# A change to a kernel

A Trainium2 kernel in Tile for eight cores. Each change is traced through the code before it is run; then its result is given, and at the end why.

## The inputs

From the reference program:

~~~python
D_MODEL = 1024
BATCH = 1
SEQ = 1024
DEPTH = 2
HEAD_DIM = 64
N_A_LAYERS = DEPTH // 2
N_B_LAYERS = DEPTH - N_A_LAYERS
MEM_LEN = 256
MEM_HEADS = 4
MEM_W = MEM_HEADS * HEAD_DIM
CONV_W = D_MODEL - MEM_W
CONV_K = 31
NSA_HEADS = (D_MODEL - MEM_W) // HEAD_DIM
NSA_W = NSA_HEADS * HEAD_DIM
NSA_KV_GROUPS = 2
HEADS_PER_GROUP = NSA_HEADS // NSA_KV_GROUPS
CMP_L = 32
CMP_STRIDE = 16
CMP_HID = 256
SEL_L = 64
N_SEL = 16
WIN = 512
Q_BLOCK = 128
D_FF = 4 * D_MODEL
KV_W = 6 * NSA_KV_GROUPS * HEAD_DIM
A_IN_W = 2 * CONV_W + MEM_W
B_IN_W = NSA_W + MEM_W + 3 * NSA_HEADS
kernel_name = 'yoco_conformer_nsa_hybrid'
~~~

The reference program's inputs, by name, type and shape, before any split over the cores:

~~~text
x: bfloat16 [1, 1024, 1024]
mem: bfloat16 [1, 256, 1024]
norm_mix_g: bfloat16 [2, 1024]
norm_mlp_g: bfloat16 [2, 1024]
mem_norm_g: bfloat16 [1024]
w_mem_kv: bfloat16 [2, 1024, 512]
mem_q_norm_g: bfloat16 [2, 64]
mem_k_norm_g: bfloat16 [2, 64]
w_out: bfloat16 [2, 1024, 1024]
w_mlp_in: bfloat16 [2, 1024, 4096]
w_mlp_out: bfloat16 [2, 4096, 1024]
a_w_in: bfloat16 [1, 1024, 1792]
a_b_glu: bfloat16 [1, 1536]
a_dw: bfloat16 [1, 31, 768]
a_dw_b: bfloat16 [1, 768]
a_ln_g: bfloat16 [1, 768]
a_ln_b: bfloat16 [1, 768]
b_w_in: bfloat16 [1, 1024, 1060]
b_gate_b: bfloat16 [1, 36]
b_q_norm_g: bfloat16 [1, 64]
kv_norm_g: bfloat16 [1024]
w_kv: bfloat16 [1024, 768]
k_norm_g: bfloat16 [3, 64]
cmp_pe_k: bfloat16 [32, 64]
cmp_pe_v: bfloat16 [32, 64]
cmp_w1_k: bfloat16 [2048, 256]
cmp_w2_k: bfloat16 [256, 64]
cmp_w1_v: bfloat16 [2048, 256]
cmp_w2_v: bfloat16 [256, 64]
~~~

## The kernel

This version passes the check below. Parts that the changes do not touch are left out, as marked.

~~~python
import numpy as np
import ml_dtypes
from concourse import mybir
import concourse.bass as bass
F32 = mybir.dt.float32
BF = mybir.dt.bfloat16
F16 = mybir.dt.float16
I32 = mybir.dt.int32
AF = mybir.ActivationFunctionType
ALU = mybir.AluOpType
AX = mybir.AxisListType
ALL = [list(range(8))]
NEG = -1.0e30
PAD = -60000.0
def input_shard_spec():
    return {}
def _tables():
    bf = ml_dtypes.bfloat16
    q = np.arange(128)
    causal = np.where(q[None, :] <= q[:, None], 0.0, NEG)
    far = np.where(q[None, :] > q[:, None], 0.0, NEG)
    n = np.arange(64)
    t = np.arange(1024)
    cm = np.where((n[None, :] * 16 + 31 <= t[:, None]) & (n[None, :] < 63), 0.0, NEG)
    cm = cm.reshape(8, 128, 64)
# ... lines 26 to 42 left out
def kernel(tc, ins, outs):
    nc = tc.nc
    V, S, G, T = nc.vector, nc.scalar, nc.gpsimd, nc.tensor
# ... lines 46 to 53 left out
    with es:
        cp = es.enter_context(tc.sbuf_pool(name="cp", bufs=1))
        wk = es.enter_context(tc.sbuf_pool(name="wk", bufs=1))
        pp = es.enter_context(tc.psum_pool(name="pp", bufs=1))
        def big(shape=(128, 2, 512), dt=F32, name="pbig"):
            return pp.tile(list(shape), dt, tag="big", bufs=2, name=name)
        def small(shape=(128, 512), dt=F32, name="psm"):
            return pp.tile(list(shape), dt, tag="sm", bufs=3, name=name)
        def outp(shape=(128, 6, 65), dt=F32, name="po"):
            return pp.tile(list(shape), dt, tag="po", bufs=1, name=name)
        def slot(shape, dt, name):
            return cp.tile(list(shape), dt, tag="r8", bufs=13, name=name)
        def ring(shape, name):
            return slot(shape, BF, name)
        pid = nc.sync.partition_id()
        E = mybir.EngineType
        es.enter_context(tc.manual_schedule(engines={E.PE, E.Activation, E.DVE, E.Pool, E.SP}))
        def drain(*gens):
            for g in gens:
                for _ in g:
                    pass
        def weave(main, side, rate):
            acc = 0.0
            for _ in main:
                acc += rate
                while acc >= 1.0:
                    acc -= 1.0
                    next(side, None)
        x = ins["x"]
        dma = nc.sync.dma_start
        dw_rows = wk.tile([31, 768], BF, tag="q16", name="dw_rows")
        dma(out=dw_rows[:], in_=ins["a_dw"][0, :, :])
        cb = cp.tile([128, 128 * 6], BF, name="cb")
# ... lines 87 to 91 left out
        hb = cp.tile([128, 384], F16, name="hb")
        dma(out=hb[:], in_=d_h[:, :])
        id16, ones16, par16 = hb[:, 0:128], hb[:, 128:256], hb[:, 256:384]
        xm = cp.tile([128, 1024], BF, tag="xm", name="xm")
        dma(out=xm[:], in_=x[0, bass.ds(pid * 128, 128), :])
        xh = cp.tile([32, 1024], BF, tag="mixT", name="xh")
        dma(out=xh[:], in_=x[0, bass.ds((pid * 128 + 992) % 1024, 32), :])
        gb = {}
        def load_g(name, ap):
            t = cp.tile([128, 1024], BF, tag="gb", bufs=2, name="g_" + name)
            dma(out=t[:], in_=ap.partition_broadcast(128))
            gb[name] = t
        load_g("mix0", ins["norm_mix_g"][0, :])
        pv_rows = cp.tile([30, 128], BF, name="pv_rows")
# ... lines 106 to 112 left out
        fl = cp.tile([128, 8], F32, name="fl")
        dma(out=fl[:], in_=d_fl[bass.ds(pid, 1), :, :].rearrange("o p f -> (o p) f"))
        dwb = wk.tile([1, 768], BF, tag="ctmp", bufs=1, name="dwb")
        dma(out=dwb[:], in_=ins["a_dw_b"][0:1, :])
        a_w = ins["a_w_in"][0, :, :].rearrange("(k p) n -> p k n", p=128)
        g_rows = cp.tile([34, 128], BF, name="g_rows")
# ... lines 119 to 123 left out
        k_rows = cp.tile([4, 64], BF, name="k_rows")
# ... lines 125 to 128 left out
        awq = cp.tile([128, 8, 256], BF, tag="r4", bufs=3, name="awq")
        dma(out=awq[:], in_=a_w[:, :, 1536:1792])
        memx = cp.tile([128, 2, 1024], BF, tag="r4", bufs=3, name="memx")
        dma(out=memx[:], in_=ins["mem"][0, :, :].rearrange("(a p) d -> p a d", p=128))
        load_g("mem", ins["mem_norm_g"][:])
        gh = cp.tile([128, 2, 64], BF, name="gh")
# ... lines 135 to 137 left out
        def load_wmk(l):
            w = slot([128, 8, 512], BF, f"wmk{l}")
            dma(out=w[:], in_=ins["w_mem_kv"][l, :, :].rearrange("(k p) n -> p k n", p=128))
            wmk.append(w)
# ... lines 142 to 149 left out
        def touch(w):
            if gate[0] is not None:
                G.tensor_copy(w[0:1, 0, 0:1], gate[0])
        def load_wout(l):
            v = ins["w_out"][l, :, :].rearrange("(k p) n -> p k n", p=128)
            us = []
            for i in range(2):
                w = ring([128, 4, 1024], f"wo{l}_{i}")
                if i == 0:
                    touch(w)
                dma(out=w[:], in_=v[:, 4 * i : 4 * i + 4, :])
                us.append(w)
            return us
# ... lines 163 to 177 left out
        mhalf = cp.tile([128, 1], F32, name="mhalf")
        V.memset(mhalf[:], -0.5)
        minus1 = cp.tile([128, 1], F32, name="minus1")
        V.memset(minus1[:], -1.0)
        def rsqrt(dst, src, eps):
            p, n = src.shape
            ve = wk.tile([128, 16], F32, tag="ve", bufs=2, name="ve")
            V.tensor_scalar(out=ve[0:p, 0:n], in0=src, scalar1=eps, scalar2=None, op0=ALU.add)
            G.tensor_tensor(out=dst, in0=ve[0:p, 0:n], in1=mhalf[0:p, :].to_broadcast([p, n]), op=ALU.pow)
        def sumsq(src, dst):
            p, n = src.shape
            jk = wk.tile([128, 1024], BF, tag="junk", bufs=2, name="jk")
            S.activation(jk[0:p, 0:n], src, AF.Square, scale=0.03125, accum_out=dst)
        def rms_of(ss):
            rs = wk.tile([128, 1], F32, tag="rs", bufs=4, name="rs")
            rsqrt(rs[0 : ss.shape[0], :], ss, 1e-6)
            return rs
        def sum_tile(n=1):
            return wk.tile([128, 4], F32, tag="ss", bufs=4, name="ss")
        def norm_split(src, rs, g, low, between=None):
            h32 = cp.tile([128, 1024], F32, tag="xres", bufs=2, name="h32")
            V.scalar_tensor_tensor(out=h32[:], in0=src, scalar=rs[:, :], in1=g[:, :], op0=ALU.mult, op1=ALU.mult)
            hi = wk.tile([128, 1024], F16, tag="h16", bufs=2, name="hi")
            S.copy(hi[:], h32[:])
            if between is not None:
                next(between)
            lo = wk.tile([128, 1024], F16, tag="junk", bufs=2, name="lo")
            low.tensor_tensor(out=lo[:], in0=h32[:], in1=hi[:], op=ALU.subtract)
            return hi, lo
        def headnorm(src3, nh, gap, out3, out_lo=None, sq=None, split=False):
            fold = len(src3.shape) == 4
            view = (lambda t: t.rearrange("p (a b) d -> p a b d", a=src3.shape[1])) if fold else (lambda t: t)
            if sq is None:
                sq = wk.tile([128, 4, 64], F32, tag="hsq", bufs=2, name="hsq")
            S.activation(view(sq[:, 0:nh, :]), src3, AF.Square, scale=0.125)
            ss = wk.tile([128, 16], F32, tag="hss", bufs=2, name="hss")
            V.tensor_reduce(out=ss[:, 0:nh], in_=sq[:, 0:nh, :], axis=AX.X, op=ALU.add)
            rs = wk.tile([128, 16], F32, tag="hrs", bufs=3, name="hrs")
            if split:
                yield
            rsqrt(rs[:, 0:nh], ss[:, 0:nh], 1e-6)
            yield
            rb = rs[:, 0:nh].unsqueeze(2).to_broadcast([128, nh, 64])
            if gap is None and out_lo is None:
                V.tensor_tensor(out=(out3 if len(out3.shape) == len(src3.shape) else view(out3)), in0=src3, in1=view(rb), op=ALU.mult)
                yield
                return
            tmp = wk.tile([128, 4, 64], F32, tag="htmp", bufs=2, name="htmp")
            V.tensor_tensor(out=tmp[:, 0:nh, :], in0=src3, in1=rb, op=ALU.mult)
            if gap is not None:
                gbc = gap.unsqueeze(1).to_broadcast([128, nh, 64])
                dst = out3 if out_lo is None else tmp[:, 0:nh, :]
                V.tensor_tensor(out=dst, in0=tmp[:, 0:nh, :], in1=gbc, op=ALU.mult)
            if out_lo is not None:
                V.tensor_copy(out3, tmp[:, 0:nh, :])
                V.tensor_tensor(out=out_lo, in0=tmp[:, 0:nh, :], in1=out3, op=ALU.subtract)
            yield
        def normed(xin, rs):
            xn = wk.tile([128, 1024], F16, tag="h16", bufs=2, name="xn")
            V.tensor_scalar(out=xn[:, 0:512], in0=xin[:, 0:512], scalar1=rs[:], scalar2=None, op0=ALU.mult)
            S.activation(xn[:, 512:1024], xin[:, 512:1024], AF.Copy, scale=rs[:])
            pts = []
            for b in range(2):
                pt = small([128, 4, 128], F16, "ptn")
                for k in range(4):
                    T.transpose(pt[:, k, :], xn[:, (4 * b + k) * 128 : (4 * b + k + 1) * 128], id16)
                pts.append(pt)
            return pts
        def with_gain(pts, dst, gc):
            V.tensor_tensor(out=dst[:, 0:4, :], in0=pts[0][:], in1=gc[:, 0:4].unsqueeze(2).to_broadcast([128, 4, 128]), op=ALU.mult)
            for k in range(4):
                S.activation(dst[:, 4 + k, :], pts[1][:, k, :], AF.Copy, scale=gc[:, 4 + k : 5 + k])
        def transpose8(h, p):
            pt = small([128, 8, 128], F16, "ptr")
            for k in range(8):
                T.transpose(pt[:, k, 0:p], h[0:p, k * 128 : (k + 1) * 128], id16[0:p, 0:p])
            return pt
        def warm(n):
            pw = big((128, 2, 512), F32, "pw")
            for _ in range(n):
                T.matmul(pw[:, 0, :], idb, cb[:, 0:512], start=True, stop=True, skip_group_check=True)
        km0 = cp.tile([128, 4, 256], F16, tag="km", name="km0")
        vm0 = cp.tile([128, 2, 4, 65], F16, tag="vm", name="vm0")
        kd0 = cp.tile([128, 4, 256], F16, tag="km0", name="kd0")
        qth = cp.tile([128, 4, 128], F16, tag="qtm", name="qth")
# ... lines 263 to 269 left out
        dwT = cp.tile([128, 6, 31], F32, name="dwT")
# ... lines 271 to 297 left out
        h_h = wk.tile([128, 1024], F16, tag="h16", bufs=2, name="h_h")
        V.scalar_tensor_tensor(out=h_h[0:32, :], in0=xh[:], scalar=rs_h[0:32, :], in1=gb["mix0"][0:32, :], op0=ALU.mult, op1=ALU.mult)
        hT = cp.tile([128, 8, 160], F16, tag="hTt", bufs=2, name="hT")
        hTl = cp.tile([128, 8, 128], F16, tag="hTt", bufs=2, name="hTl")
# ... lines 302 to 315 left out
        pv = cp.tile([128, 30], F32, name="pv")
        V.tensor_copy(pv[:], pvt[:, 0:30])
        gT = cp.tile([128, 4, 8], F32, name="gT")
        V.tensor_copy(gT[:].rearrange("p a b -> p (a b)"), pvt[:, 32:64])
        gk = cp.tile([128, 6], F32, name="gk")
# ... lines 321 to 325 left out
        bgh = cp.tile([128, 6], F32, name="bgh")
        V.tensor_scalar(out=bgh[:], in0=pv[:, 6:12], scalar1=0.5, scalar2=None, op0=ALU.mult)
        lnp = cp.tile([128, 12], F32, name="lnp")
        V.tensor_scalar(out=lnp[:], in0=pv[:, 18:30], scalar1=0.5, scalar2=None, op0=ALU.mult)
        mixT = cp.tile([128, 8, 128], F16, tag="mixT", name="mixT0")
        gm = cp.tile([128, 1, 64], F32, name="gm")
        V.tensor_tensor(out=gm[:], in0=gh[:, 0:1, :], in1=gh[:, 1:2, :], op=ALU.mult)
        V.tensor_scalar(out=gm[:], in0=gm[:], scalar1=0.125, scalar2=None, op0=ALU.mult)
        vT = cp.tile([128, 6, 160], F16, tag="v2", name="vT")
        pcv = big((128, 2, 512), F32, "pcv")
        pcf = pcv[:].rearrange("p a b -> p (a b)")
        bst = wk.tile([128, 3, 6], F32, tag="bst", name="bst")
        def proj(j):
            ub = small([128, 2, 160], F32, "ub")
            for b in range(2):
                for k in range(8):
                    T.matmul(ub[:, b, :], aw[j // 2][:, k, b, (j % 2) * 128 : (j % 2 + 1) * 128], hT[:, k, :], start=(b == 0 and k == 0), stop=(k == 7), skip_group_check=True)
            ua = wk.tile([128, 160], F16, tag="ua", bufs=2, name="ua")
            S.activation(ua[:], ub[:, 0, :], AF.Identity, bias=pv[:, j : j + 1])
            th = wk.tile([128, 160], F32, tag="th", bufs=2, name="th")
            S.activation(th[:], ub[:, 1, :], AF.Tanh, bias=bgh[:, j : j + 1], scale=0.5)
            V.scalar_tensor_tensor(out=vT[:, j, :], in0=th[:], scalar=1.0, in1=ua[:], op0=ALU.add, op1=ALU.mult)
            V.tensor_scalar(out=vT[:, j, 0:32], in0=vT[:, j, 0:32], scalar1=fl[:, 0:1], scalar2=None, op0=ALU.mult)
        def conv(j):
            for k in range(31):
                T.matmul(pcf[:, j * 128 : (j + 1) * 128], vT[:, j, 2 + k : 130 + k], dgs[j][:, k, :], start=False, stop=(k == 30 and j in (3, 5)), skip_group_check=True)
            if j % 2 == 1:
                V.bn_stats(out=bst[:, j // 2, :], in_=pcf[:, (j - 1) * 128 : (j + 1) * 128])
        qts = [None, None]
        def mem_query():
            qm0 = wk.tile([128, 4, 2, 64], F16, tag="qm0", name="qm0")
# ... lines 357 to 364 left out
            qts[0] = qt0 = cp.tile([128, 4, 128], F16, name="qt0")
# ... lines 366 to 369 left out
        memT = cp.tile([128, 8, 256], F16, tag="r4", bufs=3, name="memT")
        memTl = cp.tile([128, 8, 256], F16, tag="r4", bufs=3, name="memTl")
# ... lines 372 to 399 left out
        wkvB = cp.tile([128, 8, 256], BF, tag="r4", bufs=3, name="wkvB")
        wbs = [slot([128, 8, 512], BF, f"wb{i}") for i in range(2)]
        wbg = cp.tile([128, 8, 36], BF, name="wbg")
# ... lines 403 to 407 left out
        gateb = cp.tile([128, 36], BF, name="gateb")
        dma(out=gateb[:], in_=ins["b_gate_b"][0, :].partition_broadcast(128))
        pc_t = cp.tile([128, 192], BF, name="pc_t")
        dma(out=pc_t[:], in_=d_pc[bass.ds(pid, 1), :, :].rearrange("o p f -> (o p) f"))
        load_wmk(1)
        w1, w2 = [], []
        for nm_ in ("k", "v"):
# ... lines 415 to 417 left out
            w = cp.tile([128, 2, 64], BF, name="w2" + nm_)
            dma(out=w[:], in_=ins["cmp_w2_" + nm_][:, :].rearrange("(k p) n -> p k n", p=128))
            w2.append(w)
        pe_rows = cp.tile([16, 2, 128], BF, name="pe_rows")
# ... lines 422 to 424 left out
        def mem_kv0():
            knd = {}
            def first(a):
                pm = small([128, 512], F32, "pm")
                asl = slice(a * 128, (a + 1) * 128)
                for k in range(8):
                    T.matmul(pm[:], memT[:, k, asl], wmk[0][:, k, :], start=(k == 0), stop=False, skip_group_check=True)
                for k in range(8):
                    T.matmul(pm[:, 0:256], memTl[:, k, asl], wmk[0][:, k, 0:256], start=False, stop=(k == 7), skip_group_check=True)
                kn = wk.tile([128, 4, 3, 64], F16, tag="kn0", bufs=1, name="kn0")
                hn = headnorm(pm[:, 0:256].rearrange("p (h d) -> p h d", h=4), 4, gm[:, 0, :], kn[:, :, 0, :], kn[:, :, 2, :])
                next(hn)
                S.copy(vm0[:, a, :, 0:64], pm[:, 256:512].rearrange("p (h d) -> p h d", h=4))
                knd[a] = (kn, hn)
            def second(a):
                kn, hn = knd[a]
                drain(hn)
                V.tensor_copy(kn[:, :, 1, :], kn[:, :, 0, :])
            def third(a):
                kn = knd[a][0]
                asl = slice(a * 128, (a + 1) * 128)
                pk = small([128, 2, 4, 128], F16, "pk")
                for h in range(4):
                    T.transpose(pk[:, 0, h, :], kn[:, h, 0:2, :].rearrange("p a d -> p (a d)"), id16)
                    T.transpose(pk[0:64, 1, h, :], kn[:, h, 2, :], id16)
                V.tensor_copy(kd0[:, :, asl], pk[:, 0, :, :])
                S.copy(km0[0:64, :, asl], pk[0:64, 1, :, :])
# ... lines 452 to 456 left out
        def mem_kv1(km, vm):
            kn = wk.tile([128, 8, 64], F16, tag="kn", bufs=1, name="kn")
# ... lines 459 to 465 left out
            sq = cp.tile([128, 8, 64], F32, tag="r4", bufs=3, name="hsqm")
# ... lines 467 to 479 left out
        def query_copy(qt, h0, nh):
            qa = wk.tile([128, 6, 128], F16, tag="qa", bufs=2, name="qa")
            G.tensor_copy(qa[:, 0:nh, :], qt[:, h0 : h0 + nh, :])
            return qa
        def with_max(qa, nh, m):
            nm = wk.tile([128, 6], F16, tag="nm", bufs=3, name="nm")
            V.tensor_scalar(out=nm[:, 0:nh], in0=m[:, 0:nh], scalar1=PAD, scalar2=-1.0, op0=ALU.max, op1=ALU.mult)
            per = (nh + 1) // 2
            for b in range(2):
                pr = small([128, 512], F32, "pr")
                for i in range(per):
                    T.matmul(pr[64:65, i * 128 : (i + 1) * 128], nm[:, b * per + i : b * per + i + 1], id16, start=True, stop=True)
                S.copy(qa[64:65, b * per : (b + 1) * per, :].rearrange("p h q -> p (h q)"), pr[64:65, 0 : per * 128])
            return per
        def weighted(nh, qa, per, tiles, k_of, v_of, mask_of, np_, done, out=outp):
            po = out()
            pts = []
            def scores(kt):
                st = big((128, 2, 512), F32, "st")
                mk = mask_of(kt)
                for b in range(2):
                    o = st[0:np_, b, 0 : per * 128]
                    k_of(kt, b, o, qa, mk is None)
                    if mk is not None:
                        T.matmul(o, idb[0:np_, 0:np_], mk.unsqueeze(1).to_broadcast([np_, per, 128]), start=False, stop=True)
                pt = wk.tile([128, 2, 384], F16, tag="pt", bufs=3, name="pt")
                S.activation(pt[0:np_, :, 0 : per * 128], st[0:np_, :, 0 : per * 128], AF.Exp)
                pts.append(pt)
            def values(kt):
                for h in range(nh):
                    T.matmul(
                        po[:, h, :],
                        pts[kt][0:np_, h // per, (h % per) * 128 : (h % per + 1) * 128],
                        v_of(kt, h),
                        start=(kt == 0 and h == 0),
                        stop=(kt == tiles - 1),
                        skip_group_check=True,
                    )
# ... lines 518 to 527 left out
        def recip_sum(po, nh):
            rc = wk.tile([128, 6], F32, tag="rc", bufs=3, name="rc")
            V.tensor_scalar(out=rc[:, 0:nh], in0=po[:, 0:nh, 64], scalar1=1e-30, scalar2=None, op0=ALU.max)
            V.reciprocal(out=rc[:, 0:nh], in_=rc[:, 0:nh])
            return rc
        def mem_attention(l, qts, out3):
            pairs = list(zip(Kmem[l], qts))
            last = len(pairs) - 1
            m = wk.tile([128, 6], F32, tag="m6", bufs=3, name="m6")
# ... lines 537 to 547 left out
            def k_of(kt, b, o, qa, stop):
                for h in range(2):
                    for i, (kt_, q) in enumerate(pairs):
                        T.matmul(o[:, h * 128 : (h + 1) * 128], kt_[:, 2 * b + h, kt * 128 : (kt + 1) * 128], q[:, 2 * b + h, :], start=(i == 0), stop=(i == last))
            def done(po):
                rc = recip_sum(po, 4)
                V.tensor_tensor(out=out3, in0=po[:, 0:4, 0:64], in1=rc[:, 0:4].unsqueeze(2).to_broadcast([128, 4, 64]), op=ALU.mult)
            yield from weighted(4, qa, per, 2, k_of, lambda kt, h: Vmem[l][:, kt, h, :], lambda kt: None, 128, done)
        def mem_branch0():
            yield from mem_kv0()
            mo = wk.tile([128, 4, 64], F16, tag="kk", name="mo")
            yield from mem_attention(0, tuple(qts), mo[:])
            ptm = small([128, 2, 128], F16, "ptm")
            for i in range(2):
                T.transpose(ptm[:, i, :], mo[:, 2 * i : 2 * i + 2, :].rearrange("p h d -> p (h d)"), id16)
            V.tensor_copy(mixT[:, 6:8, :], ptm[:])
            yield
# ... lines 565 to 587 left out
        for b, (c0, c1) in enumerate(((0, 512), (512, 768))):
            T.matmul(pcf[:, c0:c1], onesb[0:1, :], dwb[:, c0:c1], start=True, stop=False, skip_group_check=True)
        next(bd[5])
        conv(0)
        drain(bd[2])
        next(mb)
        conv(1)
# ... lines 595 to 605 left out
        mv_ = wk.tile([128, 2], F32, tag="mv", name="mv_")
        warm(9)
        V.bn_aggr(out=mv_[:], in_=bst[:].rearrange("p a b -> p (a b)"))
        rl = wk.tile([128, 1], F32, tag="rl", name="rl")
        rsqrt(rl[:], mv_[:, 1:2], 1e-5)
        drain(mb)
        yn = wk.tile([128, 768], F16, tag="h16", bufs=2, name="yn")
        V.tensor_scalar(out=yn[:], in0=pcf[:, 0:768], scalar1=mv_[:, 0:1], scalar2=rl[:], op0=ALU.subtract, op1=ALU.mult)
        yy = wk.tile([128, 6, 128], F16, tag="yy", bufs=1, name="yy")
        ty = wk.tile([128, 6, 128], F16, tag="ty", bufs=1, name="ty")
# ... lines 616 to 628 left out
        def out_proj(wo, xin, xo, early, late):
            ss = sum_tile()
            px = big((128, 2, 512), F32, "px")
            def mm(b, k, first, last):
                mT, kk_ = k
                T.matmul(px[:, b, :], mT, wo[kk_ // 4][:, kk_ % 4, b * 512 : (b + 1) * 512], start=first, stop=last)
            for n, k in enumerate(early):
                for b in range(2):
                    mm(b, k, n == 0, False)
            yield
            for b in range(2):
                for n, k in enumerate(late):
                    mm(b, k, False, n == len(late) - 1)
                cs = slice(b * 512, (b + 1) * 512)
                V.tensor_tensor(out=xo[:, cs], in0=px[:, b, :], in1=xin[:, cs], op=ALU.add)
# ... lines 644 to 646 left out
        x1 = cp.tile([128, 1024], F32, tag="xres", bufs=2, name="x1")
        warm(4)
        op0 = out_proj(wo0, xm[:], x1, [(mixT[:, k, :], k) for k in (6, 7, 0, 1, 2)], [(mixT[:, k, :], k) for k in (3, 4, 5)])
        next(op0)
        rs_1 = next(op0)
        def mlp(l, xin, rs, g, wi, wo, finish, between, chunks):
            hm = cp.tile([128, 8, 128], F16, tag="hTt", bufs=2, name="hm")
            warm(8)
            with_gain(normed(xin, rs), hm, g)
            hid = cp.tile([128, 32, 128], F16, tag="hk", name=f"hid{l}")
            for u in range(8):
                ph = small([128, 4, 128], F32, "ph")
                for f in range(4):
                    for k in range(8):
                        T.matmul(ph[:, f, :], wi[u][:, k, f * 128 : (f + 1) * 128], hm[:, k, :], start=(k == 0), stop=(k == 7))
                r_ = wk.tile([128, 4, 128], F16, tag="relu", bufs=2, name="relu")
                S.activation(r_[:], ph[:], AF.Relu)
                V.tensor_tensor(out=hid[:, 4 * u : 4 * u + 4, :], in0=r_[:], in1=r_[:], op=ALU.mult)
            between()
# ... lines 666 to 671 left out
        x2 = cp.tile([128, 1024], F32, tag="xres", bufs=2, name="x2")
        s2_ = sum_tile()
        def fin0(c, cs, px):
            V.tensor_tensor(out=x2[:, cs], in0=px, in1=x1[:, cs], op=ALU.add)
            sumsq(x2[:, cs], s2_[:, c : c + 1])
        qtm1 = cp.tile([128, 4, 128], F16, tag="qtm", name="qtm1")
        qt1 = cp.tile([128, 12, 128], F16, tag="qt1", name="qt1")
        Kg = slot([128, 15, 256], F16, "Kg")
        Vg = slot([128, 15, 256], F16, "Vg")
        Vs = cp.tile([128, 8, 2, 65], F16, tag="v2", name="Vs")
        Vw = cp.tile([128, 5, 2, 65], F16, name="Vw")
        Vc = cp.tile([64, 2, 65], F16, name="Vc")
        Kc = cp.tile([128, 2, 64], F16, name="Kc")
        km1 = cp.tile([128, 4, 256], F16, tag="km", name="km1")
        vm1 = cp.tile([128, 2, 4, 65], F16, tag="vm", name="vm1")
        def fills():
# ... lines 688 to 694 left out
            G.memset(Vs[:, :, :, 64:65], 1.0)
            G.memset(Vw[:, :, :, 64:65], 1.0)
            G.memset(Vc[:, :, 64:65], 1.0)
            G.memset(Kc[64:128, :, :], 0.0)
            G.memset(Kc[64:65, :, :], 1.0)
        def between0():
            fills()
            for t in (Kg, Vg):
                G.memset(t[:, 0:7, :], 0.0)
        mlp(0, x1[:], rs_1, gT[:, 0, :], mlp0[0], mlp0[1], fin0, between0, [(256 * c, 256 * c + 256) for c in range(4)])
        mk1 = mem_kv1(km1, vm1)
        next(mk1)
        Ka = cp.tile([128, 4, 1024], F16, tag="hk", name="Ka")
        for i in range(4):
# ... lines 709 to 712 left out
        hkT = cp.tile([128, 8, 128], F16, tag="hTt", bufs=2, name="hkT")
        hqT = cp.tile([128, 8, 128], F16, tag="hTt", bufs=2, name="hqT")
        pts = normed(x2[:], rs_x)
        next(mk1)
        with_gain(pts, hkT, gT[:, 2, :])
        with_gain(pts, hqT, gT[:, 3, :])
        next(mk1)
        Cg = cp.tile([128, 8, 256], F16, tag="r4", bufs=3, name="Cg")
        with tc.collective(replica_groups=ALL, shared_outs=[Kg[:, 7:15, :], Cg[:], Vg[:, 7:15, :]], sems=3) as cc:
# ... lines 722 to 724 left out
            kk = wk.tile([128, 2, 2, 64], F16, tag="kk", name="kk")
            hn = headnorm(pkv[:].rearrange("p (a b d) -> p a b d", a=2, d=64)[:, :, 0:2, :], 4, None, kk[:].rearrange("p g a d -> p a g d"))
            next(hn)
            vsend = wk.tile([128, 256], F16, tag="vsend", bufs=3, name="vsend")
            S.copy(vsend[:].rearrange("p (a d) -> p a d", a=2), pkv[:].rearrange("p (a b d) -> p a b d", a=2, b=2)[:, :, 1, :])
            pu = [outp([128, 512], F32, "pu0")]
            for k in range(8):
                T.matmul(pu[0][:], hqT[:, k, :], wbs[0][:, k, :], start=(k == 0), stop=(k == 7))
            pkc_ = small([128, 256], F32, "pkc_")
            for k in range(8):
                T.matmul(pkc_[:], hkT[:, k, :], wkvB[:, k, :], start=(k == 0), stop=(k == 7))
            drain(hn)
            def q_norm(b, c0, n):
                return headnorm(pu[b][:, c0 : c0 + n * 64].rearrange("p (h d) -> p h d", d=64), n, None, q16[:, 8 * b + c0 // 64 : 8 * b + c0 // 64 + n, :], None, hsq[:, b, :, :], split=True)
            q16 = wk.tile([128, 16, 64], F16, tag="q16", name="q16")
            hsq = cp.tile([128, 2, 8, 64], F32, tag="r4", bufs=3, name="hsq8")
            q0 = q_norm(0, 0, 6)
            next(q0)
            next(mk1)
            csend0 = wk.tile([128, 256], F16, tag="vsend", bufs=3, name="csend0")
            S.copy(csend0[:], pkc_[:])
            pk = small([128, 2, 128], F16, "pk1")
            for g in range(2):
                T.transpose(pk[:, g, :], kk[:, g, :, :].rearrange("p a d -> p (a d)"), id16)
            ksend = wk.tile([128, 2, 128], F16, tag="ksend", name="ksend")
            V.tensor_scalar(out=ksend[:], in0=pk[:], scalar1=gk[:, 0:1], scalar2=None, op0=ALU.mult)
            pcs = small([128, 4, 64], F32, "pcs")
            for i in range(4):
                for p in range(2):
                    T.matmul(pcs[64 * p : 64 * p + 64, i, :], csend0[:, i * 64 : (i + 1) * 64], par16[:, p * 64 : (p + 1) * 64], start=True, stop=True)
            csend = wk.tile([128, 4, 64], F16, tag="vsend", bufs=3, name="csend")
            V.tensor_copy(csend[:], pcs[:])
# ... lines 757 to 763 left out
        next(q0)
        next(mk1)
        pu.append(big((128, 2, 512), F32, "pu1")[:, 0, :])
        for k in range(8):
            T.matmul(pu[1][:], hqT[:, k, :], wbs[1][:, k, :], start=(k == 0), stop=(k == 7))
        gate[0] = Cg[0:1, 0, 0:1]
        drain(q0)
        def q_t(c0):
            n = 4 if c0 == 12 else 6
            pt = small([128, 8, 128], F16, "pqt")
            for h in range(n):
                T.transpose(pt[0:64, h, :], q16[:, c0 + h, :], id16)
            if c0 == 12:
                S.copy(qtm1[0:64, :, :], pt[0:64, 0:4, :])
            elif c0 == 0:
                V.tensor_copy(qt1[0:64, 0:6, :], pt[0:64, 0:6, :])
            else:
                S.copy(qt1[0:64, 6:12, :], pt[0:64, 0:6, :])
        q1 = [q_norm(1, 0, 8), q_norm(0, 384, 2)]
        for g in q1:
            next(g)
        warm(3)
        q_t(0)
        ppe = small([128, 2, 16], BF, "ppe")
        for i in range(2):
            T.transpose(ppe[:, i, :], pe_rows[:, i, :], idb[0:16, 0:16])
        peT = cp.tile([128, 2, 16], BF, name="peT")
        S.copy(peT[:], ppe[:])
        hb_c = cp.tile([128, 4], F32, name="hb_c")
        phb = small([128, 4], F32, "phb")
        def position_bias(its):
            for it in its:
                for lp in range(16):
                    T.matmul(phb[:, it : it + 1], w1[it // 2][:, lp, (it % 2) * 128 : (it % 2 + 1) * 128], peT[:, it // 2, lp : lp + 1], start=(lp == 0), stop=(lp == 15), skip_group_check=True)
                warm(1)
        position_bias(range(4))
        S.copy(hb_c[:], phb[:])
        gates = cp.tile([128, 12, 3], F32, name="gates")
        def other_queries():
            pg = small([128, 36], F32, "pg")
            for k in range(8):
                T.matmul(pg[:], hqT[:, k, :], wbg[:, k, :], start=(k == 0), stop=(k == 7))
            gf = gates[:].rearrange("p h b -> p (h b)")
            V.tensor_tensor(out=gf, in0=pg[:], in1=gateb[:], op=ALU.add)
            yield
            q_t(6)
            yield
            q_t(12)
            S.activation(gf, gf, AF.Tanh, scale=0.5)
            V.tensor_scalar(out=gf, in0=gf, scalar1=1.0, scalar2=0.5, op0=ALU.add, op1=ALU.mult)
            yield
        mix1 = cp.tile([128, 1024], F16, tag="xm", name="mix1")
        dv, dg_ = V.partition_id(), G.partition_id()
        def key_window(i, eng=G, d=dg_):
            a, g = divmod(i, 2)
            eng.tensor_copy(Ka[0:64, i, :].rearrange("p (r t) -> p r t", t=128), Kg[64 * a : 64 * a + 64, bass.ds(d, 8), g * 128 : (g + 1) * 128])
        def value_window(dst, c0, off, n):
            for g in range(2):
                G.tensor_copy(dst[:, :, g, 0:64], Vg[:, bass.ds(dg_ + off, n), c0 + g * 64 : c0 + (g + 1) * 64])
        acc = cp.tile([128, 12, 64], F32, tag="c3", name="acc")
        def gated_sums(src, n, g, br):
            rc = recip_sum(src, n)
            if br is not None:
                V.tensor_tensor(out=rc[:, 0:n], in0=rc[:, 0:n], in1=gates[:, g * 6 : g * 6 + 6, br], op=ALU.mult)
            return rc[:, 0:n].unsqueeze(2).to_broadcast([128, n, 64])
        def combine(po, n, g, br, first, out=None):
            ps = cp.tile([128, 6, 65], F32, tag="r4", bufs=3, name="posb")
            S.copy(ps[:, 0:n, :], po[:, 0:n, :])
            rc = wk.tile([128, 6], F32, tag="rcp", bufs=2, name="rcp")
            G.tensor_scalar(out=rc[:, 0:n], in0=ps[:, 0:n, 64], scalar1=1e-30, scalar2=None, op0=ALU.max)
# ... lines 834 to 836 left out
            bc = rc[:, 0:n].unsqueeze(2).to_broadcast([128, n, 64])
            dst = acc[:, g * 6 : g * 6 + 6, :] if out is None else out
            if first or out is not None:
                G.tensor_tensor(out=dst, in0=ps[:, 0:n, 0:64], in1=bc, op=ALU.mult)
            else:
                tmp = wk.tile([128, 6, 64], F32, tag="ctmp", bufs=1, name="ctmp")
                G.tensor_tensor(out=tmp[:], in0=ps[:, 0:n, 0:64], in1=bc, op=ALU.mult)
                G.tensor_tensor(out=dst, in0=dst, in1=tmp[:], op=ALU.add)
        def combine_last(po, g, br):
            bc = gated_sums(po, 6, g, br)
            tmp = wk.tile([128, 6, 64], F32, tag="ctmp", bufs=1, name="ctmp")
            V.tensor_tensor(out=tmp[:], in0=po[:, :, 0:64], in1=bc, op=ALU.mult)
            V.tensor_tensor(out=mix1[:, g * 384 : g * 384 + 384].rearrange("p (h d) -> p h d", d=64), in0=acc[:, g * 6 : g * 6 + 6, :], in1=tmp[:], op=ALU.add)
        class Stage:
            ready = False
            def prepare(self):
                if self.qa_tag == "qa":
                    self.qa = wk.tile([128, 6, 128], F16, tag="qa", bufs=2, name="qa")
                else:
                    self.qa = cp.tile([128, 6, 128], F16, tag=self.qa_tag, bufs=2, name="qa")
                G.tensor_copy(self.qa[:, 0 : self.nh, :], self.qt[:, self.h0 : self.h0 + self.nh, :])
            def shift(self):
                nh, per = self.nh, self.nh // 2
                if self.m2 is not None:
                    self.m = wk.tile([128, 6], F32, tag="m6", bufs=3, name="m6")
                    V.tensor_reduce(out=self.m[:], in_=self.m2[:], axis=AX.X, op=ALU.max)
                nm = wk.tile([128, 6], F16, tag="nm", bufs=3, name="nm")
                V.tensor_scalar(out=nm[:, 0:nh], in0=self.m[:, 0:nh], scalar1=PAD, scalar2=-1.0, op0=ALU.max, op1=ALU.mult)
                yield
                for b in range(2):
                    pr = small([128, 512], F32, "pr")
                    for i in range(per):
                        T.matmul(pr[64:65, i * 128 : (i + 1) * 128], nm[:, b * per + i : b * per + i + 1], id16, start=True, stop=True)
                    (V.tensor_copy if b == 1 and self is slc0 else S.copy)(self.qa[64:65, b * per : (b + 1) * per, :].rearrange("p h q -> p (h q)"), pr[64:65, 0 : per * 128])
                self.ready = True
                yield
            def scores(self, kt):
                per, np_ = self.nh // 2, self.np_
                st = big((128, 2, 512), F32, "st")
                mk = self.mask_of(kt)
                for b in range(2):
                    o = st[0:np_, b, 0 : per * 128]
                    self.keys(kt, b, o, mk is None)
                    if mk is not None:
                        T.matmul(o, idb[0:np_, 0:np_], mk.unsqueeze(1).to_broadcast([np_, per, 128]), start=False, stop=True)
                self.pt = pt = wk.tile([128, 2, 384], F16, tag="pt", bufs=3, name="pt")
                S.activation(pt[0:np_, :, 0 : per * 128], st[0:np_, :, 0 : per * 128], AF.Exp)
                return pt
            def values(self, kt, pt):
                per = self.nh // 2
                if kt == 0:
                    self.po = outp()
                for h in range(self.nh):
                    T.matmul(
# ... lines 891 to 894 left out
                        stop=(kt == self.tiles - 1),
                        skip_group_check=True,
                    )
                if kt == self.tiles - 1:
                    self.finish(self.po)
        class Branch(Stage):
            nh, np_, qt = 6, 128, qt1
            def __init__(self, g, nk, koff, kidx, mask, v_of, mask_of, finish, qa_tag):
                self.__dict__.update(locals())
                self.h0, self.tiles = g * 6, nk // 128
                self.m2 = wk.tile([128, 6, 2], F32, tag="m12", bufs=3, name="m2")
            def maxima(self):
                half = self.nk // 2
                for h in range(6):
                    for i in range(2):
                        o = i * half
                        pf = small([128, 512], F32, "ps1")
                        ms_ = [(c - o, mk) for c, mk in self.mask if o <= c < o + half]
                        T.matmul(pf[:, 0:half], qt1[:, self.h0 + h, :], Ka[:, self.kidx, self.koff + o : self.koff + o + half], start=True, stop=not ms_, skip_group_check=True)
                        for i_, (c, mk) in enumerate(ms_):
                            T.matmul(pf[:, c : c + 128], idb, mk, start=False, stop=(i_ + 1 == len(ms_)), skip_group_check=True)
                        V.tensor_reduce(out=self.m2[:, h, i : i + 1], in_=pf[:, 0:half], axis=AX.X, op=ALU.max)
                        yield
            def keys(self, kt, b, o, stop):
                T.matmul(o, Ka[:, self.kidx, self.koff + kt * 128 : self.koff + (kt + 1) * 128], self.qa[:, b * 3 : b * 3 + 3, :], start=True, stop=stop)
        class Compressed(Stage):
            nh, np_, tiles, qt, m2 = 6, 64, 1, qt1, None
            def __init__(self, g, finish, qa_tag):
                self.__dict__.update(locals())
                self.h0 = g * 6
            def maxima(self):
                self.m = wk.tile([128, 6], F32, tag="m6", bufs=3, name="m6")
                ps = small([128, 6, 64], F32, "psc")
                T.matmul(ps[:], idb, pc_t[:, 0:64].unsqueeze(1).to_broadcast([128, 6, 64]), start=True, stop=False, skip_group_check=True)
                for h in range(6):
                    T.matmul(ps[:, h, :], qt1[:, self.h0 + h, :], Kc[:, self.g, :], start=False, stop=(h == 5), skip_group_check=True)
                V.tensor_reduce(out=self.m[:], in_=ps[:], axis=AX.X, op=ALU.max)
                yield
            def mask_of(self, kt):
                return pc_t[0:64, 64:192]
            def v_of(self, kt, h):
                return Vc[:, self.g, :]
            def keys(self, kt, b, o, stop):
                T.matmul(o, Kc[:, self.g, :], self.qa[:, b * 3 : b * 3 + 3, :], start=True, stop=stop)
        class Memory(Stage):
            nh, np_, tiles, qt, h0, m2 = 4, 128, 2, qtm1, 0, None
            def __init__(self, finish, qa_tag):
                self.__dict__.update(locals())
            def maxima(self):
                self.m = wk.tile([128, 6], F32, tag="m6", bufs=3, name="m6")
                for b in range(2):
                    pm = small([128, 2, 256], F32, "pms")
                    for h in range(2):
                        T.matmul(pm[:, h, :], qtm1[:, 2 * b + h, :], km1[:, 2 * b + h, :], start=True, stop=True)
                    V.tensor_reduce(out=self.m[:, 2 * b : 2 * b + 2], in_=pm[:], axis=AX.X, op=ALU.max)
                    yield
            def mask_of(self, kt):
                return None
            def v_of(self, kt, h):
                return vm1[:, kt, h, :]
            def keys(self, kt, b, o, stop):
                for h in range(2):
                    T.matmul(o[:, h * 128 : (h + 1) * 128], km1[:, 2 * b + h, kt * 128 : (kt + 1) * 128], self.qa[:, 2 * b + h, :], start=True, stop=True)
        def branch_end(n, g, br, first, out=None):
            return lambda po: combine(po, n, g, br, first, out)
        def slc_stage(g, tag):
            return Branch(g, 1024, 0, g, ((896, caus),), lambda kt, h: Vs[:, kt, g, :], lambda kt: causT if kt == 7 else None, branch_end(6, g, 1, g == 0), tag)
        def win_stage(g, finish, tag):
            return Branch(g, 640, 384, 2 + g, ((0, far), (512, caus)), lambda kt, h: Vw[:, kt, g, :], lambda kt: {0: farT, 4: causT}.get(kt), finish, tag)
        slc0, slc1 = slc_stage(0, "qa"), slc_stage(1, "hTt")
        win0, win1 = win_stage(0, branch_end(6, 0, 2, False), "gb"), win_stage(1, lambda po: combine_last(po, 1, 2), "qa")
        mem1 = Memory(branch_end(4, 0, None, True, mix1[:, 768:1024].rearrange("p (h d) -> p h d", h=4)), "qa")
        cmp0, cmp1 = Compressed(0, branch_end(6, 0, 0, False), "gb"), Compressed(1, branch_end(6, 1, 0, True), "hTt")
        def compress():
            C2 = cp.tile([128, 4, 520], F16, tag="r4", bufs=3, name="C2")
            G.memset(C2[:, :, 512:520], 0.0)
            yield
            for i in range(4):
                (V.tensor_copy if i < 2 else S.copy)(C2[:, i, 0:512].rearrange("p (r t) -> p r t", t=64), Cg[:, :, i * 64 : (i + 1) * 64])
            uu2 = cp.tile([128, 2, 4, 128], F32, tag="r4", bufs=3, name="uu2")
            uu, u2 = uu2[:, 0, :, :], uu2[:, 1, :, :]
            ge = wk.tile([128, 4, 128], F16, tag="relu", bufs=2, name="ge")
            pkc = [None]
            def hidden(i):
                for t in range(2):
                    it = i * 2 + t
                    ph = small([128, 128], F32, "phid")
                    for lp in range(16):
                        w = w1[i][:, lp, t * 128 : (t + 1) * 128]
                        T.matmul(ph[:, 0:128], w, C2[:, 2 * i : 2 * i + 2, lp : lp + 505 : 8], start=(lp == 0), stop=(lp == 15), skip_group_check=True)
                        if lp % 4 == 3:
                            yield
                    S.activation(uu[:, it, :], ph[:, 0:128], AF.Identity, bias=hb_c[:, it : it + 1])
                    S.activation(u2[:, it, :], uu[:, it, :], AF.Square)
            def gelu(i):
                sl = slice(2 * i, 2 * i + 2)
                V.scalar_tensor_tensor(out=u2[:, sl, :], in0=u2[:, sl, :], scalar=1.0 / 0.044715, in1=uu[:, sl, :], op0=ALU.add, op1=ALU.mult)
                yield
                S.activation(u2[:, sl, :], u2[:, sl, :], AF.Tanh, scale=0.7978845608028654 * 0.044715)
                yield
                V.scalar_tensor_tensor(out=ge[:, sl, :], in0=u2[:, sl, :], scalar=1.0, in1=uu[:, sl, :], op0=ALU.add, op1=ALU.mult)
                yield
            def keys_end():
                yield from gelu(0)
                pkc = small([128, 64], F32, "pkc")
                for t in range(2):
                    T.matmul(pkc[:], ge[:, t, :], w2[0][:, t, :], start=(t == 0), stop=(t == 1))
                kc_raw = wk.tile([128, 1, 64], F32, tag="kc_raw", name="kc_raw")
                V.tensor_scalar(out=kc_raw[:, 0, :], in0=pkc[:], scalar1=0.5, scalar2=None, op0=ALU.mult)
                kc16 = wk.tile([128, 1, 64], F16, tag="kc16", name="kc16")
                hn = headnorm(kc_raw[:], 1, None, kc16[:])
                next(hn)
                yield
                drain(hn)
                yield
                pkt = small([128, 128], F16, "pkt")
                T.transpose(pkt[0:64, :], kc16[:, 0, :], id16)
                V.tensor_scalar(out=Kc[0:64, :, :], in0=pkt[0:64, :].rearrange("p (g n) -> p g n", g=2), scalar1=gk[0:64, 2:3], scalar2=None, op0=ALU.mult)
                yield
            def values_end():
                yield from gelu(1)
                pvc = small([64, 2, 64], F32, "pvc")
                for g in range(2):
                    for t in range(2):
                        T.matmul(pvc[:, g, :], ge[:, 2 + t, g * 64 : (g + 1) * 64], w2[1][:, t, :], start=(t == 0), stop=(t == 1))
                S.activation(Vc[:, :, 0:64], pvc[:], AF.Copy, scale=0.5)
                yield
# ... lines 1022 to 1031 left out
        def mixed(a, b, n=1):
            for _ in a:
                for _ in range(n):
                    next(b, None)
                yield
        def chain(*gens):
            for g in gens:
                yield from g
        cm = compress()
        oq = other_queries()
        for g in q1:
            next(g)
        next(cm)
        key_window(0, V, dv)
        slc0.prepare()
        wo1 = load_wout(1)
        mlp1 = load_mlp(1)
        def take(g, n):
            for _ in range(n):
                next(g, None)
                yield
        def call(f, *a):
            f(*a)
            yield
        pre = chain(call(drain, *q1), cm, oq, mk1)
        key_window(2)
        value_window(Vs, 0, 0, 8)
        drain(mixed(slc0.maxima(), pre, 2))
        drain(slc0.shift())
        win0.prepare()
        key_window(1)
        value_window(Vw, 128, 3, 5)
        early = chain(pre, call(mem1.prepare), mem1.maxima())
        slc1_max, win1_max = slc1.maxima(), win1.maxima()
        shifts = {st: st.shift() for st in (mem1, win0, cmp0, cmp1, slc1, win1)}
        def shifted(sts, between):
            for st in sts:
                next(shifts[st])
            yield
            yield from between
            for st in sts:
                drain(shifts[st])
                yield
        side = chain(
            mixed(win0.maxima(), early),
            early,
            shifted((mem1, win0), take(slc1_max, 4)),
            call(cmp0.prepare),
            cmp0.maxima(),
            cmp1.maxima(),
            call(cmp1.prepare),
            shifted((cmp0, cmp1), take(slc1_max, 4)),
            call(slc1.prepare),
            slc1_max,
            call(key_window, 3),
            call(win1.prepare),
            shifted((slc1,), take(win1_max, 4)),
            win1_max,
            shifted((win1,), ()),
        )
        seq = [(st, kt) for st in (slc0, mem1, win0, cmp0, cmp1, slc1, win1) for kt in range(st.tiles)]
        rates = [3.0] * 10 + [2.2] * 15 + [0] * 5
        pts, owed = [], 0.0
        for n, (st, kt) in enumerate(seq):
# ... lines 1096 to 1102 left out
            if n >= 2:
                seq[n - 2][0].values(seq[n - 2][1], pts[n - 2])
        drain(side)
        mixT1 = cp.tile([128, 8, 128], F16, tag="mixT", name="mixT1")
        x3 = cp.tile([128, 1024], F32, tag="xres", bufs=2, name="x3")
        def transposed(ks):
            pt = small([128, 8, 128], F16, "ptr")
            for i, k in enumerate(ks):
                T.transpose(pt[:, i, :], mix1[:, k * 128 : (k + 1) * 128], id16)
            return pt
        S.copy(mix1[:, 0:384], acc[:, 0:6, :].rearrange("p h d -> p (h d)"))
        pt = transposed((0, 1, 2, 6, 7))
        S.copy(mixT1[:, 0:3, :], pt[:, 0:3, :])
        S.copy(mixT1[:, 6:8, :], pt[:, 3:5, :])
        op1 = out_proj(wo1, x2[:], x3, [(mixT1[:, k, :], k) for k in (0, 1, 2, 6, 7)], [(mixT1[:, k, :], k) for k in (3, 4, 5)])
        for n in range(len(seq) - 2, len(seq)):
# ... lines 1119 to 1126 left out
        def between1():
            for i in range(2):
                fins.append(slot([128, 2, 8, 256], BF, f"fin{i}"))
            views = []
            for c0, c1 in chunks:
                q = c0 // 256
                views.append(fins[q // 2][:, q % 2, :, c0 - q * 256 : c1 - q * 256])
            cc1.append(views)
            cc1.append(es.enter_context(tc.collective(replica_groups=ALL, shared_outs=[f[:] for f in fins], sems=len(chunks))))
        def fin1(c, cs, px):
            views, cc = cc1
            ob = wk.tile([128, 256], BF, tag="vsend", bufs=3, name="ob")
            ob = ob[:, 0 : cs.stop - cs.start]
            V.tensor_tensor(out=ob, in0=px, in1=x3[:, cs], op=ALU.add)
            inc = cc.remote_dma_broadcast_einops(views[c], ob, remote_sem=cc.sems[c], repeat="R p f -> S p R f")
            cc.wait_inc(cc.sems[c], inc, acquire=[views[c]])
            dma(out=out_v[:, :, cs], in_=views[c])
        mlp(1, x3[:], rs_3, gT[:, 1, :], mlp1[0], mlp1[1], fin1, between1, chunks)
~~~

## The check

Each version is built for the chip and then run in the instruction-level simulator with its race detector on. The run must end, and the outputs must be finite and agree with the reference within bounds. A version can fail by a data race, a semaphore race, a deadlock, NaN or inf, wrong values, a read of memory that it has not written, or a refusal by the build. The simulator fills memory that was never written with NaN and refuses most reads of bytes that still belong to an earlier tile. Tile gives a tile its slot at its first write; tiles of one tag take their slots in the order in which the code first writes them, while other ready work may be reordered; a deadlock over slots is found when the kernel is built. The race detector takes semaphore waits and drains, with what follows from them, as order. Queue order serves between TensorE's matmuls and transposes, except in the row-tile case below; on another engine it does not order a compute instruction's write after an earlier compute instruction's read, whatever the distance. It also counts as data races, when nothing orders them, two engines on one PSUM bank and 32-partition quadrant, reads included; two matmuls from different row tiles of one tiling mode into one bank and quadrant; and two Pool instructions in which different Q7 cores both read or both write the same 16 partitions, the cores being counted from each operand's start partition. A wait on an engine's compute instruction covers its earlier compute instructions. Most reads of SBUF or PSUM bytes last written under another tensor's name are refused, padding included.

## Change 1, to the kernel above

~~~diff
--- before.py
+++ after.py
@@ -790,14 +790,7 @@
         peT = cp.tile([128, 2, 16], BF, name="peT")
         S.copy(peT[:], ppe[:])
         hb_c = cp.tile([128, 4], F32, name="hb_c")
-        phb = small([128, 4], F32, "phb")
-        def position_bias(its):
-            for it in its:
-                for lp in range(16):
-                    T.matmul(phb[:, it : it + 1], w1[it // 2][:, lp, (it % 2) * 128 : (it % 2 + 1) * 128], peT[:, it // 2, lp : lp + 1], start=(lp == 0), stop=(lp == 15), skip_group_check=True)
-                warm(1)
-        position_bias(range(4))
-        S.copy(hb_c[:], phb[:])
+        warm(6)
         gates = cp.tile([128, 12, 3], F32, name="gates")
         def other_queries():
             pg = small([128, 36], F32, "pg")
@@ -978,12 +971,14 @@
             def hidden(i):
                 for t in range(2):
                     it = i * 2 + t
-                    ph = small([128, 128], F32, "phid")
+                    ph = (small if t else outp)([128, 129], F32, "phid")
                     for lp in range(16):
                         w = w1[i][:, lp, t * 128 : (t + 1) * 128]
                         T.matmul(ph[:, 0:128], w, C2[:, 2 * i : 2 * i + 2, lp : lp + 505 : 8], start=(lp == 0), stop=(lp == 15), skip_group_check=True)
+                        T.matmul(ph[:, 128:129], w, peT[:, i, lp : lp + 1], start=False, stop=(lp == 15), skip_group_check=True)
                         if lp % 4 == 3:
                             yield
+                    S.copy(hb_c[:, it : it + 1], ph[:, 128:129])
                     S.activation(uu[:, it, :], ph[:, 0:128], AF.Identity, bias=hb_c[:, it : it + 1])
                     S.activation(u2[:, it, :], uu[:, it, :], AF.Square)
             def gelu(i):
@@ -993,7 +988,8 @@
                 S.activation(u2[:, sl, :], u2[:, sl, :], AF.Tanh, scale=0.7978845608028654 * 0.044715)
                 yield
                 V.scalar_tensor_tensor(out=ge[:, sl, :], in0=u2[:, sl, :], scalar=1.0, in1=uu[:, sl, :], op0=ALU.add, op1=ALU.mult)
-                yield
+                for _ in range(3):
+                    yield
             def keys_end():
                 yield from gelu(0)
                 pkc = small([128, 64], F32, "pkc")
@@ -1004,9 +1000,11 @@
                 kc16 = wk.tile([128, 1, 64], F16, tag="kc16", name="kc16")
                 hn = headnorm(kc_raw[:], 1, None, kc16[:])
                 next(hn)
-                yield
+                for _ in range(3):
+                    yield
                 drain(hn)
-                yield
+                for _ in range(3):
+                    yield
                 pkt = small([128, 128], F16, "pkt")
                 T.transpose(pkt[0:64, :], kc16[:, 0, :], id16)
                 V.tensor_scalar(out=Kc[0:64, :, :], in0=pkt[0:64, :].rearrange("p (g n) -> p g n", g=2), scalar1=gk[0:64, 2:3], scalar2=None, op0=ALU.mult)
@@ -1053,14 +1051,15 @@
         def call(f, *a):
             f(*a)
             yield
-        pre = chain(call(drain, *q1), cm, oq, mk1)
+        pre = chain(iter((None,)), call(drain, q1[1]), take(cm, 3), call(drain, q1[0]), cm, oq, mk1)
         key_window(2)
         value_window(Vs, 0, 0, 8)
+        key_window(1)
+        value_window(Vw, 128, 3, 5)
+        key_window(3)
         drain(mixed(slc0.maxima(), pre, 2))
         drain(slc0.shift())
         win0.prepare()
-        key_window(1)
-        value_window(Vw, 128, 3, 5)
         early = chain(pre, call(mem1.prepare), mem1.maxima())
         slc1_max, win1_max = slc1.maxima(), win1.maxima()
         shifts = {st: st.shift() for st in (mem1, win0, cmp0, cmp1, slc1, win1)}
@@ -1083,7 +1082,6 @@
             shifted((cmp0, cmp1), take(slc1_max, 4)),
             call(slc1.prepare),
             slc1_max,
-            call(key_window, 3),
             call(win1.prepare),
             shifted((slc1,), take(win1_max, 4)),
             win1_max,
~~~

### Trace

1. Hunks in order.
 - (a) `phb`, `position_bias` and `S.copy(hb_c[:], phb[:])` go; `warm(6)` replaces them (PSUM tag "big", bufs 2). One "sm" tile fewer.
 - (b) `hidden`: `ph` becomes [128, 129] F32, from tag "po" (bufs 1) for t=0 and from "sm" (bufs 3) for t=1. There is a second matmul into column 128 per `lp`, then `S.copy` into one column of `hb_c`.
 - (c) `gelu` and `keys_end`: more bare yields.
 - (d) `pre`: one dummy step, `q1[1]`, three steps of `cm`, `q1[0]`, then `cm`, `oq`, `mk1`.
 - (e) `key_window(1)`, `value_window(Vw, 128, 3, 5)` and `key_window(3)` move ahead of `slc0.maxima()`; the later call of window 3 goes.

2. `warm(6)`: can its "big" tile find a slot? `pu[1]` still holds one "big" slot, because `q_norm(1, 0, 8)` reads it at its last step. The earlier `warm(3)` used the other slot and nothing reads it. The old code made four more "big" tiles by `warm(1)` with `pu[1]` equally alive, so the second slot is reusable after its matmuls. One tile instead of four asks for less. `idb` and `cb` are written long before. Closed.

3. Column 128: what are its written-bits at lp=0? The matmul into `ph[:, 0:128]` has `start=(lp == 0)`, M=128. The Trainium skill's PSUM page says that such a first matmul clears the bits of the whole 2 KiB bank on the quadrants it writes, here all four. The matmul into `ph[:, 128:129]` with `start=False` then meets a clear bit and overwrites. At lp=1..14 both columns groups accumulate, since no later start occurs; lp=15 ends with 16 products in each. The clear precedes the column-128 write, never follows one in the same tile. 129 × 4 = 516 bytes fit one bank. The sum is right.

4. Operands of that matmul: `w` is [128, 128] bf16, `peT[:, i, lp : lp + 1]` is [128, 1] bf16. The old call used `w1[it // 2]` and `peT[:, it // 2, ...]`; with it = 2i + t, it // 2 = i. For it=0, 1, 2, 3 the indices are 0, 0, 1, 1. The same values reach `hb_c[:, it]`. `peT` is written by `S.copy(peT[:], ppe[:])` before. Legal and identical.

5. `S.copy(hb_c[:, it : it + 1], ph[:, 128:129])`, then `S.activation(..., bias=hb_c[:, it : it + 1])`: adjacent ScalarE instructions, a write then a pointer read. The skill's VectorE page warns that a ScalarE or VectorE value can be read stale without a semaphore. Both operands are tile accesses, and Tile records the read-after-write and emits the wait; manual ordering fixes order, not semaphores. The copy also waits for the last matmul at column 128, so ScalarE enters the bank only after TensorE has left it. Each column is written once. Closed.

6. Tag "po", bufs 1: who holds it when `hidden(0)` first writes? `pu[0]` sits there. Its readers are `q0`, drained earlier, and `q1[1]`, which is `q_norm(0, 384, 2)`. The third step of that generator reads columns 384..511 and is emitted by `call(drain, q1[1])`, ahead of `take(cm, 3)`. The lone earlier `next(cm)` stops after `G.memset(C2...)`. So the release precedes the first write in program order. `q1[0]` reads `pu[1]`, in "big", so its later place does not matter here.

7. Does a `hidden` tile in "po" meet `slc0.po`? If `slc0.values(0)` wrote first, a later `phid` would wait on matmuls behind it in TensorE's queue, a deadlock.
 - `slc0.maxima()` yields 12 times and `mixed(..., pre, 2)` takes 24 steps of `pre`: 1 + 1 + 3 + 1 = 6, then 18 of `cm`, so 21 of `cm`.
 - `hidden(0)` takes 8 steps, 4 for each t.
 - How lines 1022 to 1031 order the parts is left out. If `hidden(1)` follows or is mixed with `keys_end`, its t=0 part is over by about step 13 of `cm`.
 - In a fully serial order, `keys_end` takes 5 + 3 + 3 + 1 = 12 steps, and `hidden(1)` opens at step 21. Its t=0 part ends with the reads at step 25, four more steps.
 - `values(0)` comes at n=2, after roughly 6 to 9 steps of `side` at rate 3.0, each advancing `early` once.

 Even then, `phid` is written and read before `slc0.po`. The exact loop (1096 to 1102) is left out; the margin holds on the printed rates.

8. The t=1 tile in "sm": it lives over about four yields while `pf` tiles rotate through two other slots. Before, both t values did this. No new hold.

9. `q1[0]` delayed: its last step writes q16 heads 8..13; heads 6 and 7 come from `q1[1]`. The readers, `q_t(6)` and `q_t(12)`, are in `oq`, after `cm` and both drains. `pu[1]` is released by step 6, before any `scores` takes "big". `hsq8` in "r4" was read at the first `next(g)`, so C2 and `uu2` still get slots beside `Cg`.

10. Later steps for `oq`: are `gates` written before slc0's combine? `values(7)` of slc0 falls at n=9. mem1 is scored at n=8 and needs its shift, which stands in `side` after all of `early`, hence after `oq`. Serial count after the 24 steps: 34 − 21 = 13 of `cm`, 3 of `oq`, some of `mk1`, 1 + 2 for mem1, then the shift, near 27 steps; n=8 gives about 24 to 27. That is tight if nothing else advances `side`. A `ready` flag is set in `shift`, and its only possible use is in the left-out lines, so a forced advance is likely but not visible. `gates` itself is written by about step 16, well before n=9.

11. Does the shorter wait hurt `Kc` and `Vc`? `cmp0.maxima()` stands after `early` in `side`, so all `cm` steps precede it. The extra yields only space the work out.

12. Windows moved: `key_window(1)` reads Kg[0:64] and writes Ka[0:64, 1]; `key_window(3)` reads Kg[64:128] and writes Ka[0:64, 3]. Cores counted from the start partition: 0 to 3 in both, and the same as in `key_window(2)`, so among these three key windows no different cores meet on the same source or destination block. `value_window(Vw...)` covers 128 partitions of `Vg` and `Vw`. The fills of Ka, Vw and Kg come before in program order and Tile orders them. slc0 reads index 0 of Ka, disjoint from 1 and 3. The readers of 1, 2 and 3 come later. Pool gets more work before `keys_end`'s `rsqrt`, but none of it waits for a later TensorE result. Closed.

13. Weighing: no fault found. The riskiest access is `phid` in the single "po" slot; `call(drain, q1[1])` before `take(cm, 3)` closes its front, and the step count of step 7 its back. The residual risk is in the left-out scheduling lines. The forecast is a pass.

Verdict before the run: it passes the check (chance of passing: 82 in 100).

### Result

The version passed the check.

## Why change 1 passed

A near version deadlocked:

~~~text
concourse.bass_interp.DeadlockException: Deadlock detected!
Tile phid_1809 (needed by I-1810, InstMatmult from kernel.py::977) is waiting for a slot of tag 'po' of pool 'pp' (bufs=1); all of that tag's slots are held by pu0_1637.
Tile wp1_1_1779 (needed by I-1780, InstDMACopy from kernel.py::173) is waiting for a slot of tag 'r8' of pool 'cp' (bufs=13); all of that tag's slots are held by w1k_456, w1v_460, wi1_0_1761, wi1_1_1763, wi1_2_1765, wi1_3_1767, wi1_4_1769, wi1_5_1771, wi1_6_1773, wi1_7_1775, wo1_0_1756, wo1_1_1759, wp1_0_1777.
If the tiles on a line above must be live at the same time, raise bufs= for their tag or give some of them another tag.
[cut]
~~~

From that version to this one:

~~~diff
--- before.py
+++ after.py
@@ -1052,5 +1052,5 @@
             f(*a)
             yield
-        pre = chain(iter((None,)), take(cm, 3), call(drain, *q1), cm, oq, mk1)
+        pre = chain(iter((None,)), call(drain, q1[1]), take(cm, 3), call(drain, q1[0]), cm, oq, mk1)
         key_window(2)
         value_window(Vs, 0, 0, 8)
~~~

The weakest place is `ph = (small if t else outp)([128, 129], F32, "phid")`: at t=0 it takes tag "po", which has `bufs=1`. That slot still holds `pu[0]`, whose last reader is the final multiply of `q1[1]`, `q_norm(0, 384, 2)`. Here `call(drain, q1[1])` emits that read before `take(cm, 3)` emits the first phid matmul, so the slot can be freed first.

The near version puts `take(cm, 3)` ahead of `call(drain, *q1)`. Its message says that phid_1809 waits for "po", held by pu0_1637. The loop, likely: the phid matmul waits for VectorE's multiply. VectorE has `tensor_reduce` of a `pf` from `slc0.maxima()` queued before that multiply, and that `pf` matmul stands behind phid on TensorE. The message names the slot and holder, not this loop. The "r8" line, where w1k_456 and w1v_460 are among the holders, is likely a consequence, since the hidden matmuls read them.

The rule is from the message and the code: a single-slot tile cannot be first written before the previous holder's last read, so that read must not depend on work queued behind the write. In the earlier kernel phid came from "sm", and the drain stood first in `pre`.

On a chip. No chip run of this version is shown, and a pass in the simulator leaves that open.

The trace in hindsight. Step 6 decided it, naming `pu[0]`, its reader and the drain that stands before `take(cm, 3)`; the near run shows the same holder. Step 9 is false in "writes q16 heads 8..13": `q_norm(1, 0, 8)` covers heads 8 to 15. Its conclusion stands, as `q_t(6)` and `q_t(12)` come after the drain. The other counts hold: 24 steps, 18 and 21 of `cm`, 34 in a serial order, t=0 reads at step 25. Steps 7 and 10 rested on left-out lines (the part order of `compress`, the scheduling loop, the rest of `mk1`). The pass settles for this version that no later "po" deadlock occurs and that the shift of mem1 comes in time.

To carry over. When a tile moves to a tag with `bufs=1`, find the previous holder's last reader and check that it is emitted ahead of the new first write, including reads deferred inside generators.
